# A change to a kernel

A Trainium2 kernel in raw Bass. Each change is traced through the code before it is run; then its result is given, and at the end why.

## The inputs

From the reference program:

~~~python
D_MODEL = 1024
BATCH = 1
SEQ = 512
DEPTH = 1
GRID_W = 64
MEM_LEN = 256
HEAD_DIM = 64
NA_HEADS = 8
NA_WIDTH = NA_HEADS * HEAD_DIM
CONV_WIDTH = D_MODEL - NA_WIDTH
MIX_WIDTH = NA_WIDTH + CONV_WIDTH
CONV_K = 3
NA_WIN_ROWS = 8
NA_WIN_COLS = 16
MEM_HEADS = 4
MEM_HEAD_DIM = 128
MEM_WIDTH = MEM_HEADS * MEM_HEAD_DIM
N_EXPERTS = 16
EC_CAPACITY_FACTOR = 2
EXPERT_FF = 2048
LN_EPS = 1e-5
DN_ALPHA = (2 * DEPTH) ** 0.25
DN_BETA = (8 * DEPTH) ** -0.25
kernel_name = "hybrid_na2d_shortconv_memxattn_ecmoe"
_drawn_inputs = setup_inputs
def setup_inputs(seed: int = 0) -> dict:
    key = jax.random.key(seed)
    ks = jax.random.split(key, 20)
    nrm = lambda k, shape, scale: jax.random.normal(k, shape, jnp.float32) * scale
    L = DEPTH
    return {
        "x": nrm(ks[0], (BATCH, SEQ, D_MODEL), 1.0),
        "mem": nrm(ks[1], (BATCH, MEM_LEN, D_MODEL), 1.0),
        "w_in": nrm(ks[2], (L, D_MODEL, 3 * NA_WIDTH + 3 * CONV_WIDTH), D_MODEL ** -0.5),
        "na_rpb": nrm(ks[3], (L, NA_HEADS, 2 * NA_WIN_ROWS - 1, 2 * NA_WIN_COLS - 1), 0.1),
        "conv_w": nrm(ks[4], (L, CONV_K, CONV_WIDTH), CONV_K ** -0.5),
        "w_mix_out": nrm(ks[5], (L, MIX_WIDTH, D_MODEL), MIX_WIDTH ** -0.5 * DN_BETA),
        "ln1_g": 1.0 + nrm(ks[6], (L, D_MODEL), 0.02),
        "ln1_b": nrm(ks[7], (L, D_MODEL), 0.02),
        "w_mem_q": nrm(ks[8], (L, D_MODEL, MEM_WIDTH), D_MODEL ** -0.5),
        "w_mem_k": nrm(ks[9], (L, D_MODEL, MEM_WIDTH), D_MODEL ** -0.5),
        "w_mem_v": nrm(ks[10], (L, D_MODEL, MEM_WIDTH), D_MODEL ** -0.5),
        "w_mem_out": nrm(ks[11], (L, MEM_WIDTH, D_MODEL), MEM_WIDTH ** -0.5 * DN_BETA),
        "ln2_g": 1.0 + nrm(ks[12], (L, D_MODEL), 0.02),
        "ln2_b": nrm(ks[13], (L, D_MODEL), 0.02),
        "w_router": nrm(ks[14], (L, D_MODEL, N_EXPERTS), D_MODEL ** -0.5),
        "w_exp_gate": nrm(ks[15], (L, N_EXPERTS, D_MODEL, EXPERT_FF), D_MODEL ** -0.5),
        "w_exp_up": nrm(ks[16], (L, N_EXPERTS, D_MODEL, EXPERT_FF), D_MODEL ** -0.5),
        "w_exp_down": nrm(ks[17], (L, N_EXPERTS, EXPERT_FF, D_MODEL), EXPERT_FF ** -0.5 * DN_BETA),
        "ln3_g": 1.0 + nrm(ks[18], (L, D_MODEL), 0.02),
        "ln3_b": nrm(ks[19], (L, D_MODEL), 0.02),
    }
def setup_inputs(seed=0):
    import zlib
    import numpy as np
    out = dict(_drawn_inputs(seed))
    spreads = {}
    factors = {'na_rpb': 8.0,
     'ln1_b': 2.804,
     'ln3_g': 24.741,
     'ln3_b': 24.153,
     'ln2_g': 2.678,
     'ln2_b': 3.719}
    for name, (base, spread) in spreads.items():
        noise = np.random.default_rng([zlib.crc32(name.encode()), seed]).standard_normal(out[name].shape)
        drawn = base * np.exp(spread * noise) if base else spread * noise
        out[name] = __import__('jax').numpy.asarray(drawn.astype(out[name].dtype))
    for name, factor in factors.items():
        out[name] = (out[name] * factor).astype(out[name].dtype)
    return out
~~~

## The kernel

This version passes the check below. Parts that the changes do not touch are left out, as marked.

~~~python
from contextlib import ExitStack
import concourse.bass as bass
import numpy as np
from concourse import mybir
F32 = mybir.dt.float32
F32R = mybir.dt.float32r
ALU = mybir.AluOpType
ACT = mybir.ActivationFunctionType
AX = mybir.AxisListType.X
P = 128
D, S, M = 1024, 512, 256
KT, TT, MT = D // P, S // P, M // P
GRID_W, ROWS = 64, S // 64
# ... lines 14 to 16 left out
E, CAP, FF = 16, 64, 2048
# ... lines 18 to 21 left out
SLOT = 4096
# ... lines 23 to 37 left out
C_ID, C_TRI, C_ONE, C_RANK = 0, 128, 256, 384
C_SUM = C_RANK + CAP
C_N = C_SUM + 2 * E
C_UPTO, C_BELOW = C_N, C_N + 128
C_SWAP = C_BELOW + 128
C_SEL = C_SWAP + 2 * E
C_ALL = C_SEL + 4 * E
def shape_constants():
    c = np.zeros((P, C_ALL), np.float32)
    i = np.arange(P)
    row, at = i % ROWS, i % ROWS * GRID_W + i // ROWS
# ... lines 49 to 62 left out
TN_NA, TN_X1, TN_MP, TN_AFF, TN_MASK = 0, 16, 24, 32, 33
# ... lines 64 to 71 left out
V_PIECES, MK_PIECES, MV_PIECES, CONV_PIECES = range(8, 12), range(12, 16), range(16, 20), range(20, 32)
# ... lines 73 to 87 left out
def build(nc, x, x_turned, mem_turned, dense, na_bias, conv_w, ln1_g, ln1_b,
          ln2_g, ln2_b, router, experts, ln3_g, ln3_b, consts, out):
    with ExitStack() as ctx:
        def sb(name, *shape):
            return ctx.enter_context(nc.sbuf_tensor(name, [P, *shape], F32))
        def sem(name):
            return ctx.enter_context(nc.semaphore(name))
        ring = sb("ring", SLOTS * SLOT)
        res = sb("res", TT, D)
        xT = sb("xT", KT, S)
        yt = sb("yt", SLOT)
        work = sb("work", 6 * 512)
        kv = sb("kv", 2048)
        ln = sb("ln", 2, D)
        cst = sb("cst", C_N)
# ... lines 103 to 105 left out
        def parts(name, tensor, at, *shape):
            return nc.alloc_sbuf_tensor_at(name, [P, *shape], F32R, offset=nc.lookup_mloc(tensor).addr + 4 * at)
        x_hi = parts("x_hi", xT, 0, KT, S)
        x_lo = parts("x_lo", ring, 3 * SLOT, KT, S)
        piece = parts("piece", ring, 2 * SLOT, 2, 2, KT, P)
        m_lo, m_hi = parts("m_lo", ring, 6 * SLOT, KT, M), parts("m_hi", ring, 6 * SLOT + KT * M, KT, M)
        y_hi = parts("y_hi", yt, 0, KT, S)
        y_lo = parts("y_lo", ring, 6 * SLOT, KT, S)
        out_w = [parts(f"out_w{g}", ring, s * SLOT + SLOT // 2 * a, 2, 2, 512) for g, (s, a) in enumerate(OUT_ROOM)]
        mq_w = [parts("mq_hi", ring, 7 * SLOT, KT, 512), parts("mq_lo", ring, 0, KT, 512)]
        o_hi = parts("o_hi", yt, 2048, MH, S)
        o_lo = parts("o_lo", xT, 0, MH, S)
        mo_w = [parts("mo_hi", ring, SLOT, MH, D), parts("mo_lo", ring, 2 * SLOT, MH, D)]
# ... lines 119 to 125 left out
        bias_room = [res[:, :, :].rearrange("p t d -> p (t d)"), ln[:, :, :].rearrange("p a d -> p (a d)")]
        bias = [bias_room[0][:, 2048 * n:2048 * n + 2048].rearrange("p (h n) -> p h n", h=NAH) for n in range(2)]
        bias.append(bias_room[1].rearrange("p (h n) -> p h n", h=NAH))
        edge_x = [parts(f"edge_x{n}", yt, 1024 * n, KT, P) for n in range(2)]
        taps_out = yt[:, 2048:4096].rearrange("p (m t) -> p m t", m=4)
        cq = yt[:, 0:2048].rearrange("p (h t) -> p h t", h=MH)
# ... lines 132 to 134 left out
        kmT = kv[:, 0:1024].rearrange("p (h m) -> p h m", h=MH)
        vm = kv[:, 1024:2048].rearrange("p (a n) -> p a n", a=MT)
        ident = cst[:, C_ID:C_ID + P]
        y_acc = xT[:, :, :].rearrange("p k t -> p (k t)").rearrange("p (t d) -> p t d", t=TT)
        xeT = yt[:, 0:1024].rearrange("p (k n) -> p k n", k=KT)
        hidT = yt[:, 1024:1536].rearrange("p (s n) -> p s n", s=4)
        ye = yt[:, 1536:2560]
        scat = yt[:, 2560:3072].rearrange("p (t n) -> p t n", t=TT)
        pick = yt[:, 3072:3584].rearrange("p (t e n) -> p t e n", t=TT, e=2)
        pick_g = yt[:, 3584:4096].rearrange("p (t e n) -> p t e n", t=TT, e=2)
        last_scat = [scat, yt[:, 3072:3584].rearrange("p (t n) -> p t n", t=TT)]
        last_hidT = [hidT, work[:, 0:512].rearrange("p (s n) -> p s n", s=4)]
        last_y = [ye[:, 512 * e:512 * e + 512] for e in range(2)]
        silu = [work[:, 512 * b:512 * b + 512] for b in range(2)]
        hid = [work[:, 1024 + 512 * b:1536 + 512 * b] for b in range(2)]
        rank = kv[:, 0:64].rearrange("p (i t e) -> p i t e", i=PAIRS, t=TT)
        gate = kv[:, 64:128].rearrange("p (i t e) -> p i t e", i=PAIRS, t=TT)
        aff = kv[:, 128:192].rearrange("p (t e) -> p t e", t=TT)
        mask_tok = kv[:, 192:320].rearrange("p (a n) -> p a n", a=2)
        ranked_tok = kv[:, 320:448].rearrange("p (a n) -> p a n", a=2)
        halves = slice(0, 2 * E)
        afft, left = work[halves, 0:256], work[halves, 256:512]
# ... lines 157 to 163 stand in the diff
        ln2_cols = [wr[:, KT * EP + KT * n:KT * EP + KT * n + KT] for n in range(2)]
        router_t, x1_logits, o_logits = work[:, 0:512], work[:, 512:1024], work[:, 1024:1536]
        wo_router = work[:, 0:MH * EP].rearrange("p (h e) -> p h e", h=MH)
        biased = work[:, 0:KT * EP].rearrange("p (k e) -> p k e", k=KT)
        col_sums = stat[:, 64:96]
        sum_groups = [cst[:, C_SUM + n * E:C_SUM + n * E + E] for n in range(2)]
        router_sums = stat[:, 64:96].rearrange("p (a e) -> p a e", a=2)
        def mv_of(t):
            return stat[:, 96 + 2 * t:98 + 2 * t]
# ... lines 173 to 190 left out
        junk = work[:, 2048:2048 + D]
# ... lines 192 to 196 left out
        pj, ps, pt, pv = bank[0:2], bank[2:4], bank[4:6], bank[6:8]
        px = pt + pv
# ... lines 199 to 205 left out
        ln_in = sem("ln_in")
# ... lines 207 to 213 left out
        mo_hi_split, mo_lo_split, mem_hi = sem("mo_hi_split"), sem("mo_lo_split"), sem("mem_hi")
        att_hi, conv_gated, conv_hi, x1_hi = (sem(n) for n in ("att_hi", "conv_gated", "conv_hi", "x1_hi"))
        exp_in = [sem(f"exp_in{s}") for s in range(SLOTS)]
        two_in = [sem(f"two_in{s}") for s in range(SLOTS // 2)]
# ... lines 218 to 224 stand in the diff
        turn_kept = [sem(f"turn_kept{b}") for b in range(2)]
        projected = sem("projected")
        proj_kept = [sem(f"proj_kept{b}") for b in range(2)]
# ... lines 228 to 231 left out
        var_ready, gained, rstd_ready, normed = (sem(n) for n in ("var_ready", "gained", "rstd_ready", "normed"))
# ... lines 233 to 235 left out
        half_picked, picked, mixed, mix_kept = (sem(n) for n in ("half_picked", "picked", "mixed", "mix_kept"))
# ... lines 237 to 242 left out
        late_in, top_round, lists_ready, swapped, above_ready = (
            sem(n) for n in ("late_in", "top_round", "lists_ready", "swapped", "above_ready"))
# ... lines 245 to 272 left out
        def exp_chunk(j, first):
            if first and j in IN_XT:
                return xT[:, :, :].rearrange("p k t -> p (k t)").rearrange("p (k n) -> p k n", k=4)
            s = ((FIRST_SLOT[j] if first else j + RING_AT) + RING_AT) % SLOTS
# ... lines 277 to 282 left out
        low, high, both = slice(0, 512), slice(512, 1024), slice(0, 1024)
# ... lines 284 to 313 left out
        def _(sp):
# ... lines 315 to 319 left out
            def load_rooms(j, rooms, landed):
                for row, cols, room in rooms:
                    sp.dma_start(room, exp_src(0, j)[:, row, cols]).then_inc(landed, 16)
# ... lines 323 to 346 left out
            sp.dma_start(cst[:], consts[:, 0:C_N]).then_inc(cst_in, 16)
# ... lines 348 to 359 left out
            sp.dma_start(res[:], x.rearrange("(t p) d -> p t d", p=P)).then_inc(res_in, 16)
# ... lines 361 to 376 left out
            sp.dma_start(late, consts[:, C_N:C_ALL]).then_inc(late_in, 16)
# ... lines 378 to 390 left out
            for j in range(FIRST_LOTS, CPP):
                if j in IN_HALVES:
                    sp.wait_ge(half_used, IN_HALVES.index(j) + 1)
# ... lines 394 to 412 left out
            for a, row in enumerate((ln3_g, ln3_b)):
                sp.dma_start(ln[:, a, :], row.to_broadcast([P, D])).then_inc(ln_in, 16)
# ... lines 415 to 417 left out
            for a in range(2):
                sp.wait_ge(normed, 3 * TT + a)
                cols = slice(512 * a, 512 * a + 512)
                sp.dma_start(out[0, S - P:S, cols], y_acc[:, TT - 1, cols]).then_inc(stored, 16)
            sp.wait_ge(stored, 16 * (TT + 1))
        @block.gpsimd
        def _(pool):
            nc.gpsimd.memset(neg_half, -0.5).then_inc(half_set, 1)
            for a in range(2):
                k = slice(4 * a, 4 * a + 4)
                pool.wait_ge(first_hi, a + 1)
                nc.gpsimd.tensor_tensor(piece[:, 0, 1, k, :], raw_piece(0)[:, k, :], piece[:, 0, 0, k, :].bitcast(F32),
                                        ALU.subtract).then_inc(first_lo, 1)
            def out_low(g):
# ... lines 432 to 435 left out
                nc.gpsimd.tensor_tensor(lo, raw, hi.bitcast(F32), ALU.subtract).then_inc(out_lo_pool, 1)
            for p in range(1, PIECES):
                pool.wait_ge(hi_split, p)
                nc.gpsimd.tensor_tensor(piece[:, p % 2, 1, :, :], raw_piece(p), piece[:, p % 2, 0, :, :].bitcast(F32),
                                        ALU.subtract).then_inc(lo_split, 1)
# ... lines 441 to 446 left out
            def last_inverse_std(t):
                pool.wait_ge(squared, t + 1)
                nc.gpsimd.tensor_scalar(last_var(t), row_sq(t), 1.0 / D, EPS, ALU.mult, ALU.add).then_inc(var_summed, 1)
# ... lines 450 to 453 left out
            for n in range(2 * TT):
                inverse_std(n)
                for g in range(2 * n, min(2 * n + 2, MQ_GROUPS)):
                    k = slice(2 * g, 2 * g + 2)
                    pool.wait_ge(mq_hi_split, g + 1)
                    nc.gpsimd.tensor_tensor(mq_w[1][:, k, :], pre_chunk(CH_MQ)[:, k, :], mq_w[0][:, k, :].bitcast(F32),
                                            ALU.subtract).then_inc(mq_lo_split, 1)
                if n == TT - 1:
                    for h in range(MO_GROUPS):
                        pool.wait_ge(mo_hi_split, h + 1)
                        nc.gpsimd.tensor_tensor(mo_w[1][:, h, :], pre_chunk(CH_MO)[:, h, :],
                                                mo_w[0][:, h, :].bitcast(F32), ALU.subtract).then_inc(mo_lo_split, 1)
            pool.wait_ge(exp_used, IN_XT[-1] + 1)
            for a in range(2):
                nc.gpsimd.tensor_scalar(y_acc[:, 2 * a:2 * a + 2, :], res[:, 2 * a:2 * a + 2, :], ALPHA, None,
                                        ALU.mult).then_inc(y_started, 1)
# ... lines 470 to 472 left out
        def _(act):
            def load_ln(g, b):
                act.dma_start(ln[:, 0, :], g.to_broadcast([P, D])).then_inc(ln_in, 16)
                act.dma_start(ln[:, 1, :], b.to_broadcast([P, D])).then_inc(ln_in, 16)
# ... lines 477 to 481 left out
            def split(p):
# ... lines 483 to 488 left out
                nc.scalar.activation(piece[:, p % 2, 0, :, :], raw_piece(p), ACT.Copy).then_inc(hi_split, 1)
            def keep_turn(n, dst):
                act.wait_ge(turned, n + 1)
                nc.scalar.activation(dst, pt[n % 2][:, :].rearrange("p (a b) -> p a b", a=4), ACT.Copy)\
                    .then_inc(turn_kept[n % 2], 1)
            def keep_proj(n, dst, width=512):
                act.wait_ge(projected, n + 1)
                nc.scalar.activation(dst, pj[n % 2][:, 0:width], ACT.Copy).then_inc(proj_kept[n % 2], 1)
            def split_x(k):
                act.wait_ge(x_in[k // 2], 16)
                nc.scalar.activation(x_hi[:, k, :], x_raw[:, k, :], ACT.Copy).then_inc(x_hi_kept, 1)
            def split_first(a):
                k = slice(4 * a, 4 * a + 4)
                act.wait_ge(first_in, 16)
                nc.scalar.activation(piece[:, 0, 0, k, :], raw_piece(0)[:, k, :], ACT.Copy).then_inc(first_hi, 1)
# ... lines 504 to 511 left out
            nc.scalar.activation(edge_x[0].rearrange("p k (s t) -> p k s t", s=2), edge_tokens(x_raw), ACT.Copy)                .then_inc(edge_hi_kept, 1)
# ... lines 513 to 525 left out
            for a in range(2):
                k = slice(4 * a, 4 * a + 4)
                nc.scalar.activation(m_hi[:, k, :], memT[:, k, :], ACT.Copy).then_inc(mem_hi_split, 1)
# ... lines 529 to 531 left out
            for a in range(2):
                nc.scalar.activation(vp[:, a, :], px[a][:, :], ACT.Copy).then_inc(v_kept_act, 1)
            def keep_att(hp):
                act.wait_ge(pv_done, 4 * hp + 4)
                nc.scalar.activation(y_hi[:, hp, :], pv[hp % 2][:, :], ACT.Copy).then_inc(att_hi, 1)
            def split_out(g):
                raw, hi, _ = out_group(g)
                nc.scalar.activation(hi, raw, ACT.Copy).then_inc(out_hi, 1)
            for u in range(NU):
# ... lines 541 to 556 left out
                for n in FILL[u]:
# ... lines 558 to 564 left out
                    elif n >= PJ_B:
                        act.wait_ge(conv_gated, n - PJ_B + 1)
                        nc.scalar.activation(y_hi[:, 4 + n - PJ_B, :], pj[n % 2][:, :], ACT.Copy).then_inc(conv_hi, 1)
# ... lines 568 to 591 left out
            for g in range(MQ_GROUPS):
                k = slice(2 * g, 2 * g + 2)
                nc.scalar.activation(mq_w[0][:, k, :], pre_chunk(CH_MQ)[:, k, :], ACT.Copy).then_inc(mq_hi_split, 1)
            def keep_x1(t):
                for a in range(2):
                    n = TN_X1 + 2 * t + a
                    act.wait_ge(turned, n + 1)
                    nc.scalar.activation(x_hi[:, 4 * a:4 * a + 4, P * t:P * t + P],
                                         pt[n % 2][:, :].rearrange("p (a b) -> p a b", a=4), ACT.Copy).then_inc(x1_hi, 1)
            def mem_exp(v):
# ... lines 602 to 604 left out
                for j in range(2):
                    nc.scalar.activation(pr[b][:, j, :], ps[b][:, M * j:M * j + M], ACT.Exp,
                                         bias=nmax[b][:, j:j + 1], scale=float(P) ** -0.5,
                                         accum_out=ssum[b][:, j:j + 1]).then_inc(exped, 1)
            def keep_mem(v):
                t, hp = divmod(v, 2)
                act.wait_ge(pv_done, NU + v + 1)
                nc.scalar.activation(o_hi[:, 2 * hp:2 * hp + 2, P * t:P * t + P],
                                     pv[v % 2][:, 0:256].rearrange("p (j n) -> p j n", j=2), ACT.Copy)\
# ... lines 614 to 622 left out
            for h in range(MH):
                keep_proj(PJ_MQ + 4 + h, cq[:, h, 256:512], 256)
                nc.scalar.activation(mo_w[0][:, h, :], pre_chunk(CH_MO)[:, h, :], ACT.Copy).then_inc(mo_hi_split, 1)
# ... lines 626 to 635 left out
                if v:
                    keep_mem(v - 1)
            keep_mem(MU - 1)
            act.wait_ge(o_logits_done, 1)
# ... lines 640 to 645 stand in the diff
            def keep_hidden(i, e, g, to):
                act.wait_ge(hid_turned, i * 4 + (2 * e + g + 1))
                nc.scalar.activation(to, bank[4][:, :].rearrange("p (s n) -> p s n", s=4), ACT.Copy).then_inc(hidT_kept, 1)
            def experts(i, last=False):
                for e in range(1 if last else 2):
# ... lines 651 to 655 left out
                    if last:
                        nc.scalar.activation(last_y[e], bank[5][:, :], ACT.Copy).then_inc(last_ye, 1)
                        continue
                    for n in range(2):
                        nc.scalar.activation(ye[64 * e:64 * e + 64, 512 * n:512 * n + 512],
                                             bank[5][64 * n:64 * n + 64, :], ACT.Copy).then_inc(ye_kept, 1)
# ... lines 662 to 666 left out
            for t in range(TT):
                if t:
                    act.wait_ge(parts_summed, t)
                nc.scalar.activation(junk, y_acc[:, t, :], ACT.Copy, scale=-1.0 / D, accum_out=minus_parts[:, t:t + 1])\
# ... lines 671 to 675 left out
            nc.scalar.activation(last_y[1], bank[5][:, :], ACT.Copy, accum_out=last_y_sum).then_inc(last_ye, 1)
# ... lines 677 to 683 left out
        def _(pe):
            def turn(n, blocks):
                if n >= 2:
                    pe.wait_ge(turn_kept[n % 2], n // 2)
                for a, (src, rows, cols) in enumerate(blocks):
                    mm = nc.tensor.transpose(pt[n % 2][0:cols, a * P:a * P + rows], src, ident[0:rows, 0:rows])
# ... lines 690 to 704 left out
            def keep_clock(n):
                for _ in range(n):
                    nc.tensor.matmul(pv[0][:, 0:128], ident, cst[:, 0:128], start=True, stop=True)
            def turns_kept(n):
                for b in range(2):
                    pe.wait_ge(turn_kept[b], n // 2 + 1)
            def v_from_x(p):
                hi, lo = (piece[:, p % 2, h].rearrange("p k n -> p (k n)").rearrange("p (k n) -> p k n", k=2)
                          for h in range(2))
                k0 = 2 * (p - V_PIECES[0])
# ... lines 715 to 772 left out
            def mem_v(p):
                hi, lo = (piece[:, p % 2, h].rearrange("p k n -> p (k n)").rearrange("p (k n) -> p k n", k=2)
                          for h in range(2))
                k0 = 2 * (p - MV_PIECES[0])
# ... lines 777 to 814 left out
            def na_pv(u):
                hp, g = divmod(u, 4)
                n = TN_NA + u
                pe.wait_ge(turn_kept[n % 2], n // 2 + 1)
# ... lines 819 to 910 left out
            def mem_pv(v):
                t, hp = divmod(v, 2)
                n = TN_MP + v
                pe.wait_ge(turn_kept[n % 2], n // 2 + 1)
# ... lines 915 to 952 left out
            def router_turned():
# ... lines 954 to 956 left out
                for h in range(MH):
                    nc.tensor.matmul(pj[n % 2][:, E * h:E * h + E], router_t[:, P * h:P * h + P], sum_groups[0],
                                     start=True, stop=True)
                nc.tensor.matmul(pj[n % 2][:, E * MH:E * MH + 2 * E], cst[:, C_ONE:C_ONE + P], col_sums, start=True,
# ... lines 961 to 981 left out
            for part, o in enumerate((o_hi, o_lo)):
                for h in range(MH):
                    mm = nc.tensor.matmul(ps[1][EP * h:EP * h + EP, :], wo_router[:, h, :], o[:, h, :].bitcast(F32),
                                          start=part == 0, stop=part == 1)
            mm.then_inc(o_logits_done, 1)
            for t in range(TT):
                mm = nc.tensor.matmul(ps[0][:, E * t:E * t + E], x1_logits[:, P * t:P * t + P], sum_groups[1], start=True,
# ... lines 989 to 991 left out
            for t in range(TT):
                mm = nc.tensor.matmul(ps[1][:, E * t:E * t + E], o_logits[:, P * t:P * t + P], sum_groups[0], start=True,
                                      stop=True)
            mm.then_inc(logits_done, 1)
            keep_clock(10)
            pe.wait_ge(aff_ready, 1)
            turn(TN_AFF, [(aff[:, 2 * b:2 * b + 2, :].rearrange("p t e -> p (t e)"), P, 2 * E) for b in range(2)])
# ... lines 999 to 1005 stand in the diff
                .then_inc(swapped, 1)
            keep_clock(5)
            pe.wait_ge(chosen_ready, 1)
            turn(TN_MASK, [(chosen[:, a, P * b:P * b + P], 2 * E, P) for a in range(2) for b in range(2)])
            pe.wait_ge(above_ready, 1)
# ... lines 1011 to 1025 stand in the diff
                    mm.then_inc(gathered, 1)
            def expert_in(i, j, first, last=False):
                if last:
                    pe.wait_ge(one_in[j % SLOTS], 16 * (j // SLOTS + 1))
                elif first and j == EARLY:
                    pe.wait_ge(early_in, 16 * len(early))
                elif first and j == SCATTERED:
                    pe.wait_ge(scattered_in, 16 * len(scattered))
                elif first and j in IN_XT:
                    pe.wait_ge(xT_in, 16 * (IN_XT.index(j) + 2))
                elif first:
# ... lines 1037 to 1041 left out
            def turn_scat(e):
                pe.wait_ge(picked, PAIRS + 1 + e)
# ... lines 1044 to 1046 left out
            def last_scatter(e, t, to, start):
                for n in range(2):
                    h = slice(64 * n, 64 * n + 64)
                    mm = nc.tensor.matmul(to[n], last_scat[e][h, t, :], last_y[e][h, :], start=start, stop=True)
                return mm
            def start_tile(t, halves=(0, 1)):
                for n in halves:
# ... lines 1054 to 1094 left out
            def scatter_before(i, cs):
                for c in cs:
# ... lines 1097 to 1099 left out
                    else:
                        pe.wait_ge(mix_kept, i * MIX + (c - MIX))
                    mm = nc.tensor.matmul(pv[(c + 1) % 2][:, :], scat[:, t, :], ye[:, 512 * n:512 * n + 512],
                                          start=True, stop=True)
# ... lines 1104 to 1112 stand in the diff
                        pe.wait_ge(picked, i + 1)
                        if not first:
                            pe.wait_ge(mix_kept, i * MIX)
                        for t in range(TT):
# ... lines 1117 to 1119 left out
                    for g in range(2):
                        if not first or e:
                            pe.wait_ge(hid_ready, i * 4 + (2 * e + g - 1))
                        for n in range(4):
                            j = CPE * e + 4 * g + n
                            if j == 0:
                                pe.wait_ge(xe_kept, i * 2 + 1)
                                if not first:
                                    pe.wait_ge(xe_kept, i * 2 + 2)
                            if j == 1 and first:
                                gather(5, 8)
                            if j in (2, 3) and not first:
# ... lines 1132 to 1134 left out
                            expert_in(i, j, first, last)
                            for k in range(4):
                                kk = 4 * (n // 2) + k
                                for c in range(2):
                                    mm = nc.tensor.matmul(bank[2 * g + n % 2][64 * c:64 * c + 64, :],
                                                          xeT[:, kk, 64 * e:64 * e + 64],
                                                          exp_rhs(j, first, k, c), start=kk == 0, stop=kk == KT - 1)
                                if first and k == 1 and j in [USED_FIRST[m] for m in IN_HALVES]:
                                    mm.then_inc(half_used, 1)
# ... lines 1144 to 1167 left out
                    for g in range(2):
# ... lines 1169 to 1172 left out
                        if e and g == 0:
                            pe.wait_ge(half_picked, i + 2)
# ... lines 1175 to 1195 left out
        def _(dve):
            links = [0]
            def link(ins):
                links[0] += 1
                ins.then_inc(vec, 1)
                dve.wait_ge(vec, links[0])
            def keep_turn(n, dst):
                dve.wait_ge(turned, n + 1)
                nc.vector.tensor_copy(dst, pt[n % 2][:, :].rearrange("p (a b) -> p a b", a=4))\
                    .then_inc(turn_kept[n % 2], 1)
            nc.vector.memset(kv[:, 0:512], 1.0).then_inc(ones_set, 1)
# ... lines 1207 to 1211 left out
            nc.vector.tensor_tensor(edge_x[1].rearrange("p k (s t) -> p k s t", s=2), edge_tokens(x_raw),
                                    edge_x[0].rearrange("p k (s t) -> p k s t", s=2).bitcast(F32), ALU.subtract)                .then_inc(edge_lo_kept, 1)
# ... lines 1214 to 1280 left out
            for g in DVE_GROUPS:
                raw, hi, lo = out_group(g)
                dve.wait_ge(out_hi, HI_ORDER.index(g) + 1)
                nc.vector.tensor_tensor(lo, raw, hi.bitcast(F32), ALU.subtract).then_inc(out_lo_dve, 1)
                if g == 3:
                    att_low(3)
            def variance(t, nth):
# ... lines 1288 to 1290 left out
                nc.vector.tensor_scalar(var_eps, mv_of(t)[:, 1:2], EPS, None, ALU.add).then_inc(var_ready, 1)
            def gain(buf, t, nth):
                dve.wait_ge(ln_in, 32 * (nth // TT + 1))
                row = buf[:, t, :]
                nc.vector.scalar_tensor_tensor(row, row, mv_of(t)[:, 0:1], ln[:, 0, :], ALU.subtract, ALU.mult)\
                    .then_inc(gained, 1)
            def shift(buf, t, nth):
                dve.wait_ge(gained, nth + 1)
                dve.wait_ge(rstd_ready, nth + 1)
                row = buf[:, t, :]
                nc.vector.scalar_tensor_tensor(row, row, rstd(t), ln[:, 1, :], ALU.mult, ALU.add).then_inc(normed, 1)
# ... lines 1302 to 1322 left out
            def x1_low(t):
                for a in range(2):
                    n = TN_X1 + 2 * t + a
                    dve.wait_ge(x1_hi, 2 * t + a + 1)
                    nc.vector.tensor_tensor(y_lo[:, 4 * a:4 * a + 4, P * t:P * t + P],
                                            pt[n % 2][:, :].rearrange("p (a b) -> p a b", a=4),
                                            x_hi[:, 4 * a:4 * a + 4, P * t:P * t + P].bitcast(F32), ALU.subtract)\
                        .then_inc(turn_kept[n % 2], 1)
            dve.wait_ge(res_in, 16)
            for t in range(TT):
                for a in range(2):
                    add_half(PJ_OUT, t, a)
                norm(res, t, t)
# ... lines 1336 to 1340 left out
            def mem_max(v):
# ... lines 1342 to 1344 left out
                link(nc.vector.tensor_reduce(nmax[b], ps[b][:, :].rearrange("p (j n) -> p j n", j=2), AX, ALU.max, negate=True))
                nc.vector.tensor_scalar(nmax[b], nmax[b], float(P) ** -0.5, None, ALU.mult).then_inc(maxed, 1)
            mem_max(0)
            mem_max(1)
            def mem_low(v):
                t, hp = divmod(v, 2)
                at = (slice(None), slice(2 * hp, 2 * hp + 2), slice(P * t, P * t + P))
                dve.wait_ge(mem_hi, v + 1)
                nc.vector.tensor_tensor(o_lo[at], pv[v % 2][:, 0:256].rearrange("p (j n) -> p j n", j=2),
                                        o_hi[at].bitcast(F32), ALU.subtract).then_inc(att_kept[v % 2], 1)
            normalise(NU)
            for v in range(MU):
                t = (v - 4) // 2
                if v == 1:
                    n = PJ_ROUTER
                    dve.wait_ge(projected, n + 1)
                    link(nc.vector.memset(wo_router, 0.0))
                    nc.vector.tensor_copy(wo_router[:, :, 0:E], pj[n % 2][:, 0:E * MH].rearrange("p (h e) -> p h e", h=MH))
                    nc.vector.tensor_copy(router_sums, pj[n % 2][:, E * MH:E * MH + 2 * E]
# ... lines 1364 to 1375 left out
                if v == 5:
                    norm(res, t, TT + t)
            variance(1, TT + 1)
            gain(res, 1, TT + 1)
            mem_low(MU - 1)
            add_half(PJ_MO, 2, 0)
            shift(res, 1, TT + 1)
            add_half(PJ_MO, 2, 1)
            variance(2, TT + 2)
            gain(res, 2, TT + 2)
            for a in range(2):
                add_half(PJ_MO, 3, a)
# ... lines 1388 to 1393 stand in the diff
                v = router_sums[:, n, :]
# ... lines 1395 to 1400 stand in the diff
            dve.wait_ge(rstd_ready, 2 * TT)
            link(nc.vector.tensor_tensor(aff, aff, per_tile(rstd(0)), ALU.mult))
# ... lines 1403 to 1420 stand in the diff
                if r == rounds - 1:
                    nc.vector.max(top8, values).then_inc(lists_ready, 1)
                    break
# ... lines 1424 to 1429 stand in the diff
            other = bass.AP(other.tensor, other.offset + CAP, [list(other.ap[0]), [-1, 1 + CAP]])
            link(nc.vector.tensor_tensor(least, lists, other, ALU.min))
            link(nc.vector.tensor_reduce(threshold, least, AX, ALU.max))
            link(nc.vector.tensor_scalar(chosen[:, 0, :], afft, threshold, None, ALU.is_gt))
            nc.vector.tensor_scalar(chosen[:, 1, :], afft, threshold, None, ALU.is_equal).then_inc(chosen_ready, 1)
            link(nc.vector.tensor_reduce(above, chosen[:, 0, :], AX, ALU.add))
# ... lines 1436 to 1444 stand in the diff
            link(nc.vector.tensor_tensor(ranked_tok, ps[1][:, 0:2 * TT * E].rearrange("p (a n) -> p a n", a=2), mask_tok, ALU.mult))
            in_pairs = [ranked_tok[:, a, :].rearrange("p (t i e) -> p t i e", t=TT, e=2) for a in range(2)]
            link(nc.vector.tensor_tensor(rank.rearrange("p i t e -> p t i e"), in_pairs[0], in_pairs[1], ALU.add))
            ranks = cst[:, C_RANK:C_RANK + CAP]
# ... lines 1449 to 1461 stand in the diff
                    nc.vector.tensor_copy(xeT[:, 4 * a:4 * a + 4, :], pv[a][:, :].rearrange("p (k n) -> p k n", k=4))\
                        .then_inc(xe_kept, 1)
            def experts(i, last=False):
                def gated_twice(e):
                    v, w = pick[:, :, e:e + 1, :], gate[:, LAST, :, e:e + 1]
                    nc.vector.tensor_tensor(
                        pick_g, bass.AP(v.tensor, v.offset, [list(v.ap[0]), [2 * CAP, TT], [0, 2], [1, CAP]]),
                        bass.AP(w.tensor, w.offset, [list(w.ap[0]), [2, TT], [0, 2], [0, CAP]]), ALU.mult).then_inc(picked, 1)
# ... lines 1470 to 1481 left out
                for e in range(2):
# ... lines 1483 to 1485 left out
                    elif e:
                        dve.wait_ge(mixed, i * MIX + 1)
                        nc.vector.tensor_copy(scat, pv[0][:, :].rearrange("p (t n) -> p t n", t=TT)).then_inc(mix_kept, 1)
                        picks(i + 1)
                    for g in range(2):
# ... lines 1491 to 1495 left out
                        nc.vector.tensor_tensor(hid[g], bank[2 * g + 1][:, :], silu[g], ALU.mult).then_inc(hid_ready, 1)
# ... lines 1497 to 1501 left out
                dve.wait_ge(y_started, 2)
                for c in range(2 * TT):
                    t, n = divmod(c, 2)
# ... lines 1505 to 1512 stand in the diff
            experts(LAST, last=True)
            def last_gain(t):
                dve.wait_ge(tile_done, t + 1)
                nc.vector.scalar_tensor_tensor(y_acc[:, t, :], tile_psum(t), minus_mean(t), ln[:, 0, :], ALU.add, ALU.mult)\
                    .then_inc(last_gained, 1)
            def last_shift(t, cols=slice(0, D)):
                row = y_acc[:, t, cols]
                dve.wait_ge(last_gained, t + 1)
                dve.wait_ge(last_rstd[t], 1)
                nc.vector.scalar_tensor_tensor(row, row, rstd(t), ln[:, 1, cols], ALU.mult, ALU.add).then_inc(normed, 1)
            dve.wait_ge(parts_summed, TT)
            dve.wait_ge(means_summed, 1)
            nc.vector.scalar_tensor_tensor(minus_means, bank[5][:, 0:TT], -1.0 / D, minus_parts, ALU.mult, ALU.add)\
                .then_inc(means_kept, 1)
            dve.wait_ge(means_kept, 1)
            dve.wait_ge(ln_in, 32 * 3)
# ... lines 1529 to 1534 left out
            for a in range(2):
                last_shift(TT - 1, slice(512 * a, 512 * a + 512))
_INS = ["x", "x_turned", "mem_turned", "dense", "na_bias", "conv_w", "ln1_g", "ln1_b", "ln2_g", "ln2_b", "router", "w_exp", "ln3_g", "ln3_b"]
def expert_chunks(gate, up, down):
    out = np.empty((E, CPE, P, 4, 1024), np.float32)
    for n in range(8):
        w = (gate, up)[n % 2][0].reshape(E, 2, 4, P, 2, 1024)
        out[:, n] = w[:, n % 4 // 2, :, :, n // 4].transpose(0, 2, 1, 3)
    out[:, 8:] = down[0].reshape(E, 4, 4, P, D).transpose(0, 1, 3, 2, 4)
    return out.reshape(E * CPE // 2, 2, P, SLOT).transpose(0, 2, 1, 3).reshape(E * CPE // 2, P, 2 * SLOT)
def by_column(x):
    return x.reshape(ROWS, GRID_W, D).transpose(1, 0, 2).reshape(S, D)
def bias_table(rpb):
    i = np.arange(P)
    x = np.arange(16)
    cols = [np.where(x < 8, x, 48 + x)] + [16 * n - 8 + x for n in (1, 2, 3)]
    out = np.empty((P, 3, NAH, 2, 16, ROWS), np.float32)
    dr = np.arange(ROWS)[None, None, :] - (i % 8)[:, None, None] + ROWS - 1
    for kind, g in enumerate((0, 1, 3)):
        col = (16 * g + i // 8)[:, None, None]
        start = np.clip(col - WIN_C // 2, 0, GRID_W - WIN_C)
        for a in range(2):
            key = cols[(g + a) % 4][None, :, None]
# ... lines 1558 to 1602 left out
~~~

## The check

Each version is built for the chip and then run in the instruction-level simulator with its race detector on. The run must end, and the outputs must be finite and agree with the reference within bounds. A version can fail by a data race, a semaphore race, a deadlock, NaN or inf, wrong values, a read of memory that it has not written, or a refusal by the build. The simulator fills memory that was never written with NaN and refuses most reads of bytes that still belong to an earlier tile.

## Change 1, to the kernel above

~~~diff
--- before.py
+++ after.py
@@ -157,7 +157,8 @@
         lists, least = work[halves, 512:513 + CAP], work[halves, 580:581 + CAP]
         chosen = work[halves, 1024:1536].rearrange("p (a n) -> p a n", a=2)
         threshold, above, above_of = work[halves, 700:701], work[halves, 704:705], kv[halves, 448:512]
-        late = yt[:, 0:C_ALL - C_N]
+        late, order = yt[:, 0:C_ALL - C_N], parts("order", yt, 384, 3, P)
+        mask_r = parts("mask_r", kv, 192, 2, TT * E)
         def late_const(at, width):
             return late[:, at - C_N:at - C_N + width]
         router_w = wr[:, 0:KT * EP].rearrange("p (k e) -> p k e", k=KT)
@@ -218,7 +219,7 @@
         one_in = [sem(f"one_in{s}") for s in range(SLOTS)]
         early_in, xT_in, scattered_in = sem("early_in"), sem("xT_in"), sem("scattered_in")
         gate_kept, gathered, xe_kept = sem("gate_kept"), sem("gathered"), sem("xe_kept")
-        half_used = sem("half_used")
+        half_used, first_picked, order_kept = sem("half_used"), sem("first_picked"), sem("order_kept")
         half_in, y_started = sem("half_in"), sem("y_started")
         exp_used = sem("exp_used")
         turned = sem("turned")
@@ -640,6 +641,10 @@
             nc.scalar.activation(o_logits, ps[1][:, :], ACT.Copy).then_inc(o_logits_kept, 1)
             act.wait_ge(lmaxed, 1)
             nc.scalar.activation(aff, aff, ACT.Exp).then_inc(lexped, 1)
+            nc.scalar.activation(order[:, 0, :], cst[:, C_TRI:C_TRI + P], ACT.Copy).then_inc(order_kept, 1)
+            act.wait_ge(late_in, 16)
+            nc.scalar.activation(order[:, 1:3, :], late_const(C_UPTO, 2 * P).rearrange("p (a n) -> p a n", a=2), ACT.Copy)\
+                .then_inc(order_kept, 1)
             def keep_silu(i, e, g):
                 act.wait_ge(exp_used, i * CPP + (CPE * e + 4 * g + 3))
                 nc.scalar.activation(silu[g], bank[2 * g][:, :], ACT.Silu).then_inc(silu_done, 1)
@@ -999,7 +1004,7 @@
             keep_clock(7)
             for r in range(CAP // 8 - 1):
                 pe.wait_ge(top_round, r + 1)
-                keep_clock(3)
+                keep_clock(3 if r < CAP // 8 - 2 else 1)
             pe.wait_ge(lists_ready, 1)
             pe.wait_ge(late_in, 16)
             nc.tensor.matmul(ps[0][halves, 0:1 + CAP], late_const(C_SWAP, 2 * E)[halves, :], lists, start=True, stop=True)\
@@ -1011,15 +1016,18 @@
             pe.wait_ge(turn_kept[TN_MASK % 2], TN_MASK // 2 + 1)
             ranks = ps[1][:, 0:2 * TT * E].rearrange("p (a n) -> p a n", a=2)
             n = TT * E
-            nc.tensor.matmul(ranks, cst[:, C_TRI:C_TRI + P], mask_tok, start=True, stop=False)
+            pe.wait_ge(order_kept, 2)
+            nc.tensor.matmul(ranks, order[:, 0], mask_r[:, :, :], start=True, stop=False)
             for d in range(1, TT):
-                nc.tensor.matmul(ranks[:, :, E * d:n], late_const(C_UPTO, P), mask_tok[:, :, 0:n - E * d], start=False, stop=False)
-                nc.tensor.matmul(ranks[:, :, 0:n - E * d], late_const(C_BELOW, P), mask_tok[:, :, E * d:n], start=False, stop=False)
+                nc.tensor.matmul(ranks[:, :, E * d:n], order[:, 1], mask_r[:, :, 0:n - E * d], start=False, stop=False)
+                nc.tensor.matmul(ranks[:, :, 0:n - E * d], order[:, 2], mask_r[:, :, E * d:n], start=False, stop=False)
             nc.tensor.matmul(ranks[:, 1, :], cst[halves, C_ONE:C_ONE + P], above_of, start=False, stop=True).then_inc(ranked, 1)
             keep_clock(6)
-            def gather(k0, k1):
+            def gather(k0, k1, first=False):
                 for k in range(k0, k1):
                     for t in range(TT):
+                        if first and k == 0 and t == TT // 2:
+                            pe.wait_ge(half_picked, 1)
                         mm = nc.tensor.matmul(pv[k // 4][:, P * (k % 4):P * (k % 4) + P], res[:, t, P * k:P * k + P],
                                               pick[:, t].rearrange("p e n -> p (e n)"), start=t == 0, stop=t == TT - 1)
                 if k1 % 4 == 0:
@@ -1104,9 +1112,9 @@
                     mm.then_inc(mixed, 1)
             def pair(i, first=False, last=False):
                 if first:
-                    pe.wait_ge(half_picked, 1)
+                    pe.wait_ge(first_picked, 1)
                     pe.wait_ge(normed, 2 * TT)
-                    gather(0, 4)
+                    gather(0, 4, first=True)
                     gather(4, 5)
                 for e in range(2):
                     if e and not last:
@@ -1388,6 +1396,11 @@
             variance(3, TT + 3)
             shift(res, 2, TT + 2)
             lg = ps[0][:, 0:TT * E].rearrange("p (t e) -> p t e", t=TT)
+            def last_gain_part(cols):
+                dve.wait_ge(ln_in, 32 * 2)
+                row = res[:, TT - 1, cols]
+                nc.vector.scalar_tensor_tensor(row, row, mv_of(TT - 1)[:, 0:1], ln[:, 0, cols], ALU.subtract, ALU.mult)\
+                    .then_inc(gained, 1)
             def per_tile(a, step=1):
                 return bass.AP(a.tensor, a.offset, [list(a.ap[0]), [step, TT], [0, E]])
             def per_expert(n):
@@ -1395,6 +1408,7 @@
                 return bass.AP(v.tensor, v.offset, [list(v.ap[0]), [0, TT], [1, E]])
             link(nc.vector.tensor_tensor(aff, per_expert(0), per_tile(mv_of(0), 2), ALU.mult))
             dve.wait_ge(x1_part_done, 1)
+            link(nc.vector.memset(lists[:, 0:1], 2.0))
             link(nc.vector.tensor_tensor(aff, lg, aff, ALU.subtract))
             dve.wait_ge(logits_done, 1)
             link(nc.vector.tensor_tensor(aff, ps[1][:, 0:TT * E].rearrange("p (t e) -> p t e", t=TT), aff, ALU.add))
@@ -1403,18 +1417,15 @@
             link(nc.vector.tensor_tensor(aff, aff, per_expert(1), ALU.add))
             link(nc.vector.tensor_reduce(lmax, aff, AX, ALU.max))
             nc.vector.tensor_tensor(aff, aff, per_tile(lmax), ALU.subtract).then_inc(lmaxed, 1)
+            last_gain_part(slice(0, 256))
             dve.wait_ge(lexped, 1)
             link(nc.vector.tensor_reduce(lsum, aff, AX, ALU.add))
             link(nc.vector.reciprocal(lrec, lsum))
             nc.vector.tensor_tensor(aff, aff, per_tile(lrec), ALU.mult).then_inc(aff_ready, 1)
             dve.wait_ge(aff_ready, 1)
-            nc.vector.tensor_copy(gate.rearrange("p i t e -> p t i e"), aff.rearrange("p t (i e) -> p t i e", e=2))\
-                .then_inc(gate_kept, 1)
-            gain(res, TT - 1, 2 * TT - 1)
-            link(nc.vector.memset(lists[:, 0:1], 2.0))
+            last_gain_part(slice(256, 512))
             dve.wait_ge(turned, TN_AFF + 1)
-            nc.vector.tensor_copy(afft, pt[TN_AFF % 2][halves, 0:256]).then_inc(turn_kept[TN_AFF % 2], 1)
-            dve.wait_ge(turn_kept[TN_AFF % 2], TN_AFF // 2 + 1)
+            afft = pt[TN_AFF % 2][halves, 0:256]
             rounds = CAP // 8
             for r in range(rounds):
                 top8, values = lists[:, 8 * r + 1:8 * r + 9], left if r else afft
@@ -1424,6 +1435,7 @@
                 link(nc.vector.max(top8, values))
                 nc.vector.match_replace(left, top8, values, -1.0).then_inc(top_round, 1)
                 dve.wait_ge(top_round, r + 1)
+            last_gain_part(slice(512, D))
             dve.wait_ge(lists_ready, 1)
             dve.wait_ge(swapped, 1)
             other = ps[0][halves, 0:1 + CAP]
@@ -1436,9 +1448,10 @@
             dve.wait_ge(late_in, 16)
             nc.vector.tensor_scalar(above_of, late_const(C_SEL, TT * E)[halves, :], above, None, ALU.mult).then_inc(above_ready, 1)
             dve.wait_ge(turned, TN_MASK + 1)
-            nc.vector.tensor_copy(mask_tok.rearrange("p a (b n) -> p a b n", b=2),
+            nc.vector.tensor_copy(mask_r.rearrange("p a (b n) -> p a b n", b=2),
                                   pt[TN_MASK % 2][:, :].rearrange("p (a b n) -> p a b n", a=2, b=2)[:, :, :, 0:2 * E])\
                 .then_inc(turn_kept[TN_MASK % 2], 1)
+            dve.wait_ge(gained, 2 * TT + 2)
             shift(res, TT - 1, 2 * TT - 1)
             dve.wait_ge(ranked, 1)
             dve.wait_ge(turn_kept[TN_MASK % 2], TN_MASK // 2 + 1)
@@ -1449,13 +1462,15 @@
             ranks = bass.AP(ranks.tensor, ranks.offset, [list(ranks.ap[0]), [0, 2 * TT], [1, CAP]])
             one = pick.rearrange("p t e n -> p (t e) n")
             one_g = pick_g.rearrange("p t e n -> p (t e) n")
+            def by_slot(a, i):
+                v = a[:, bass.ds(i, 1)]
+                return bass.AP(v.tensor, v.offset, [list(v.ap[0]), [1, 2 * TT], [0, CAP]])
+            def pick_gates(i):
+                nc.vector.tensor_tensor(one_g, one, by_slot(gate, i), ALU.mult).then_inc(picked, 1)
             def picks(i):
-                def by_slot(a):
-                    v = a[:, bass.ds(i, 1)]
-                    return bass.AP(v.tensor, v.offset, [list(v.ap[0]), [1, 2 * TT], [0, CAP]])
-                nc.vector.tensor_tensor(one, ranks, by_slot(rank), ALU.is_equal).then_inc(half_picked, 1)
+                nc.vector.tensor_tensor(one, ranks, by_slot(rank, i), ALU.is_equal).then_inc(half_picked, 1)
                 dve.wait_ge(half_picked, i + 1)
-                nc.vector.tensor_tensor(one_g, one, by_slot(gate), ALU.mult).then_inc(picked, 1)
+                pick_gates(i)
             def keep_gathered(i):
                 for a in range(2):
                     dve.wait_ge(gathered, i * 2 + (a + 1))
@@ -1505,8 +1520,18 @@
                     dve.wait_ge(mixed, i * MIX + (c + 2))
                     y = y_acc[:, t, 512 * n:512 * n + 512]
                     nc.vector.tensor_tensor(y, pv[(c + 1) % 2][:, :], y, ALU.add).then_inc(mix_kept, 1)
+            for a in range(2):
+                t = slice(2 * a, 2 * a + 2)
+                ranks_of, rank_of = ranks[:, 0:4], rank[:, 0, t]
+                rank_of = bass.AP(rank_of.tensor, rank_of.offset, [list(rank_of.ap[0]), [1, 4], [0, CAP]])
+                nc.vector.tensor_tensor(one[:, 4 * a:4 * a + 4], ranks_of, rank_of, ALU.is_equal)\
+                    .then_inc(half_picked if a else first_picked, 1)
+            nc.vector.tensor_copy(gate.rearrange("p i t e -> p t i e"), aff.rearrange("p t (i e) -> p t i e", e=2))\
+                .then_inc(gate_kept, 1)
             dve.wait_ge(gate_kept, 1)
-            picks(0)
+            dve.wait_ge(first_picked, 1)
+            dve.wait_ge(half_picked, 1)
+            pick_gates(0)
             keep_gathered(0)
             with dve.Fori(0, LAST) as i:
                 experts(i)
~~~

### Trace

1. The diff, in order.
 - `order` (F32R, `yt` 384:768) and `mask_r` (F32R, `kv` 192:320) are new.
 - Semaphores `first_picked` and `order_kept` are new.
 - ACT fills `order` in two copies.
 - PE does one keep-clock matmul in the last top-8 round.
 - PE rank matmuls read `order` and `mask_r`; `gather` gets a mid-wait on `half_picked`; `pair` waits `first_picked`.
 - DVE gets `last_gain_part`; the memset of `lists[:, 0:1]` moves up; the gate copy moves down; `afft` becomes PSUM.
 - The mask copy writes `mask_r`; a wait `gained >= 10` is added.
 - `picks` is split, and the first picks go in two halves.

2. Room for `order`. `late` holds C_ALL - C_N = 128+128+32+64 = 352 words, so `late` is `yt` 0:352 and `order` is 384:768: disjoint. Could an older tenant still be read there? `cq` covers `yt` 0:2048, and PE reads it for the memory scores. ACT writes `order` after `o_logits_done`, which comes from PE matmuls issued after those scores, and matmuls complete in program order. Closed. Could an expert chunk be streaming into those words (the room lists are left out)? `xeT` is `yt` 0:1024 and is written early in the first pair, its first half before the first expert matmul (`pe.wait_ge(xe_kept, ...)` at j == 0), so a first-pair chunk there would likely already be destroyed in the passing version. The later overwrite by `xeT` follows `gathered`, behind the rank matmuls that read `order`. ACT's own read of `late` is also covered, since PE waits on `order_kept`.

3. Who writes `order`, before which read? ACT increments `order_kept` twice: slot 0 from `cst`, slots 1:3 from `late_const(C_UPTO, 256)`, which is `late` 0:256, viewed [P,2,128]. PE waits `order_kept >= 2`. For `cst`, ACT is behind semaphores of PE transposes that use `ident`, loaded by the same DMA. For `late`, ACT waits `late_in` itself. Can that wait block? PE already waits `late_in` before the swap matmul, and ACT's next printed work, `keep_silu`, lies behind PE's later expert matmuls, so no printed edge closes a cycle.

4. F32R rank matmuls. `mask_r` has 2 x 64 = 128 words at `kv` 192, exactly `mask_tok`. DVE writes it as F32R over all 128 partitions, with `turn_kept[1]` becoming 17; PE waits TN_MASK // 2 + 1 = 17. DVE's later F32 read through `mask_tok` waits for the same 17. The mask is 0 or 1 from `is_gt`/`is_equal`; the order constants are named as triangular and comparison matrices (their filling lines are left out), and 0/1 values survive rounding. Shapes: d = 1 moves [2,48] into columns 16:64; d = 3 moves [2,16] into 48:64. The first matmul with `start=True` covers all 128 columns, so the later ones, including the F32 `above_of` matmul with K = 32, add. Both operands have F32R producers.

5. `afft` in PSUM. TN_AFF = 32 lands in `pt[0]`, bank 4, partitions 0:32, columns 0:256, by two transposes of 128 columns. DVE waits `turned >= 33`. Readers are `max`, `match_replace` (output `left` in SBUF) and the two `chosen` operations: one PSUM tensor input each, legal. Does another engine touch bank 4 meanwhile? `keep_clock` writes `pv[0]`, bank 6; the swap writes `ps[0]`, bank 2; the mask turn writes `pt[1]`, bank 5, after `chosen_ready`. The Trainium skill's PSUM page makes collisions a matter of bank and quadrant, and these banks differ. Hidden-layer turns into bank 4 come after PE has passed `chosen_ready`; `is_gt` is linked before the `is_equal` that signals it.

6. The removed copy also removed an increment, so `turn_kept[0]` ends at 16 rather than 17. Who needs 17? `turn(33)` waits `turn_kept[1] >= 16`; the rank stage waits on index 1; no printed later turn uses index 0 (hidden turns signal `hid_turned`). No printed wait is starved.

7. The moved memset writes `work[0:32, 512]`, which is column 0 of `x1_logits`. Is PE still reading it? It follows `dve.wait_ge(x1_part_done, 1)`. The increment line is left out, but DVE reads `lg`, the result of exactly those `x1_logits` matmuls, behind the same wait. The other logits live at 1024:1536. `top8` writes start at column 513, so 2.0 remains until the swap; `link` orders it.

8. The gain in parts: 0:256, 256:512, 512:1024 cover the row once. `gained` is 7 after tiles up to index 6, then 8, 9, 10; DVE waits 10 = 2*TT+2 before `shift`, whose own wait of 8 is then already met. `ln_in >= 64` equals the old 32*(7//4+1). No part touches `aff`, so running the first while ACT exponentiates is safe. The mean comes from `variance(3, ...)`, whose `gain` successor elsewhere follows just as directly. A hidden waiter on `gained` at 8 cannot be judged from the printed lines.

9. Gate copy moved: `aff` is `kv` 128:192, `mask_r` 192:320, `ranked_tok` 320:448, `above_of` 448:512, `rank` 0:64. Nothing overwrites `aff` in between, and `gate` (64:128) is waited on by `gate_kept` before `pick_gates(0)`.

10. Split picks. For a = 0, `one[:, 0:4]` is t 0,1 with `rank` offset 0; for a = 1, `one[:, 4:8]` is t 2,3 with offset 4. The rank layout (i t e) gives step 1 over four values, matching. `first_picked` becomes 1, then `half_picked` 1. PE starts k = 0 with t = 0,1 and waits `half_picked >= 1` at t = 2; later k follow in order. DVE waits both before `pick_gates(0)`, making `picked` 1. In the loop, `picks(i + 1)` brings `half_picked` to i + 2, matching `pe.wait_ge(half_picked, i + 2)`. PE reading t 0,1 beside DVE writing t 2,3 touches disjoint bytes.

11. Weighing. The riskiest new accesses are the early memset over `x1_logits`, closed by `dve.wait_ge(x1_part_done, 1)`, and the PSUM-resident `afft`, closed by `pe.wait_ge(chosen_ready, 1)` and the bank numbers. All counts agree. What remains open is hidden waits on `gained` and a builder rule on F32R operands, neither visible as a fault. The forecast is that the version passes.

Verdict before the run: it passes the check (chance of passing: 86 in 100).

### Result

The version read memory that it had not written, or went out of bounds.

~~~text
RuntimeError: Attempt to read data for sbuf tensor kv (id: 11) accessed memory that's potentially conflicting with
  - mask_r_73 (line 107, 
~~~

## Trying a fix

The message is a refused read through sbuf tensor `kv`, whose bytes conflict with `mask_r_73`, allocated at line 107 of the build, the line in `parts`; the rest is cut off. `mask_r` lies at `kv` words 192:320, and so does `mask_tok`, 192 + 2 * 64 = 320. Change 1 made DVE's mask copy write `mask_r`, but the later multiply of `ps[1]` into `ranked_tok` still reads `mask_tok`, a `kv` view. The wait on `turn_kept[TN_MASK % 2]` supplies time order, but the bytes belong to the tensor written last. The repair must read the mask through its owner, in F32, as the `x_hi` and `piece` subtractions do with `bitcast(F32)`. Keeping the F32R copy preserves the rank matmuls. `rank`, `gate`, `aff`, `ranked_tok` and `above_of` lie outside 192:320; `late` ends at 352, before `order` at 384. No other printed read has the slip.

~~~diff
--- before.py
+++ after.py
@@ -1456,5 +1456,6 @@
             dve.wait_ge(ranked, 1)
             dve.wait_ge(turn_kept[TN_MASK % 2], TN_MASK // 2 + 1)
-            link(nc.vector.tensor_tensor(ranked_tok, ps[1][:, 0:2 * TT * E].rearrange("p (a n) -> p a n", a=2), mask_tok, ALU.mult))
+            link(nc.vector.tensor_tensor(ranked_tok, ps[1][:, 0:2 * TT * E].rearrange("p (a n) -> p a n", a=2),
+                                         mask_r[:, :, :].bitcast(F32), ALU.mult))
             in_pairs = [ranked_tok[:, a, :].rearrange("p (t i e) -> p t i e", t=TT, e=2) for a in range(2)]
             link(nc.vector.tensor_tensor(rank.rearrange("p i t e -> p t i e"), in_pairs[0], in_pairs[1], ALU.add))
~~~

The multiply now names the tensor that owns the bytes, with the same shape [128, 2, 64], the same words and the same F32 reading of 0 and 1. No semaphore count or space total changes. Later writes through `yt` over `order` should take those bytes back, as writes over `y_hi` do. What remains is a second fault behind this read, in the split picks, a left-out wait on `gained` or `gate_kept`, or a left-out reader of `mask_tok`; passing is likely. Chance of passing: 86 in 100.

The patched version passed the check.

The run confirms that the multiply's read through `mask_tok` was the fault and that no second one hid behind it; nothing was run on a chip. The patch changes only the name and adds a bitcast to the old dtype: bytes, waits and arithmetic are as before, so it quiets the ownership check and gives up nothing. "The repair must read the mask through its owner" is too strong, since a second F32 copy of the mask from `pt[1]` could also serve. `mask_tok` keeps its definition, now without a printed reader.

## Why change 1 failed

The rule that decides the case is the check's own: it refuses most reads of bytes that still belong to another tensor. Ownership goes by the tensor named in the last write, so equal addresses do not make two names interchangeable.

In the passing kernel the mask copy wrote `mask_tok` itself, so writer and reader shared the name `kv`. By the code a chip would likely be unharmed by the version that failed: the words are the same and the wait on `turn_kept[TN_MASK % 2]` precedes the read. That is not run.

The trace in hindsight. Step 4 went wrong. It saw the exact pair, "DVE's later F32 read through `mask_tok` waits for the same 17", and closed it on timing and on the address ("exactly `mask_tok`"). It assumed that equal bytes make two tensor names interchangeable. The printed code showed otherwise: `parts` calls `nc.alloc_sbuf_tensor_at`, which makes a new tensor, and the kernel reads such tensors as F32 through their own name, as in `hi.bitcast(F32)` and `o[:, h, :].bitcast(F32)`.

Step 8 leaned on the untouched `gain` for its source of the mean: `last_gain_part` drops no wait that `gain` had, so that conclusion stands. The counts of 17, 33 and 10 recount correctly, and the patched version leaves those places alone. Step 11 carried the error of step 4 on: it named the memset and the PSUM `afft` as the riskiest accesses, left the read through `mask_tok` off its list of what remained open, and forecast a pass.

To carry over. When a change moves a write to a new tensor allocated over an existing one, list every read of those bytes up to their next write and check that it names the new tensor, with a bitcast where the reader needs another dtype; matching addresses and semaphore counts do not satisfy this simulator.
